# A change to a kernel

A Trainium2 kernel in Tile. Each change is traced through the code before it is run; then its result is given, and at the end why.

## The inputs

From the reference program:

~~~python
D_MODEL = 1024
BATCH = 1
SEQ = 512
DEPTH = 1
N_META = 16
CHUNK = 128
PAD = CHUNK - N_META
RET_HEADS = 4
RET_DK = D_MODEL // RET_HEADS
RET_DV = 2 * RET_DK
SB_HEADS = D_MODEL // 64
SB_DH = 64
D_FF = -(-8 * D_MODEL // (3 * 256)) * 256
ROPE_BASE = 10000.0
NORM_EPS = 1e-6
GN_EPS = 1e-5
PROJ_SPLIT = (
    RET_HEADS * RET_DK,
    RET_HEADS * RET_DK,
    RET_HEADS * RET_DV,
    RET_HEADS * RET_DV,
    SB_HEADS * SB_DH,
    SB_HEADS * SB_DH,
    SB_HEADS * SB_DH,
    D_MODEL,
    D_MODEL,
)
PROJ_WIDTH = sum(PROJ_SPLIT)
HEAD_DIM = 64
MIX_WIDTH = D_MODEL
W_A = MIX_WIDTH // 2
W_B = MIX_WIDTH - W_A
N_HEADS_A = W_A // HEAD_DIM
N_HEADS_B = W_B // HEAD_DIM
CONV_A_WIDTH = 3
CONV_B_WIDTH = 31
IN_PROJ_WIDTH = 3 * W_A + 2 * W_B
D_FF_2 = ((8 * D_MODEL // 3 + 255) // 256) * 256
RMS_EPS = 1e-6
LN_EPS = 1e-5
_drawn_inputs = setup_inputs
def setup_inputs(seed=0):
    out = dict(first_inputs(seed))
    for name, value in second_inputs(seed + 1).items():
        if name != "x":
            out[name + "_2"] = value
    return out
def setup_inputs(seed=0):
    import zlib
    import numpy as np
    out = dict(_drawn_inputs(seed))
    spreads = {}
    factors = {'norm_mix_post': 2.669,
     'norm_ffn_pre': 2.716,
     'norm_ffn_post': 12.965,
     'conv_b_bias_2': 43.416,
     'ln_b_gain_2': 155.24,
     'ln_b_bias_2': 200.0,
     'pre_mix_norm_2': 4.566,
     'post_mix_norm_2': 15.38,
     'pre_ffn_norm_2': 3.675,
     'post_ffn_norm_2': 17.784,
     'meta_tokens_2': 2.678}
    for name, (base, spread) in spreads.items():
        noise = np.random.default_rng([zlib.crc32(name.encode()), seed]).standard_normal(out[name].shape)
        drawn = base * np.exp(spread * noise) if base else spread * noise
        out[name] = __import__('jax').numpy.asarray(drawn.astype(out[name].dtype))
    for name, factor in factors.items():
        out[name] = (out[name] * factor).astype(out[name].dtype)
    return out
~~~

## The kernel

This version passes the check below. Parts that the changes do not touch are left out, as marked.

~~~python
from contextlib import ExitStack
import numpy as np
import concourse.bass as bass
import concourse.tile as tile
from concourse import mybir
from concourse.masks import make_identity
F32 = mybir.dt.float32
F32R = mybir.dt.float32r
BF16 = mybir.dt.bfloat16
AF = mybir.ActivationFunctionType
ALU = mybir.AluOpType
PSUM = bass.MemoryType.PSUM
D = 1024
T = 512
NM = 16
L = T + NM
H_R = 4
# ... lines 18 to 23 stand in the diff
    return ("B", name, r0, nk, c0, ncol)
def _feat(name, c0):
# ... lines 26 to 37 stand in the diff
        if m < 8:
            p.append(_feat("w_in", GB + 128 * m))
    for h in range(H_R):
        for base in (RQ, RK):
            for d in range(2):
                p.append(_feat("w_in", base + 256 * h + 128 * d))
        if h > 0:
            for mm in range(4):
                p.append(("R", "w_ret_out", 512 * (h - 1), mm))
        for base in (RV, RG):
            for b in range(2):
                for kk in range(2):
                    p.append(_blk("w_in", 512 * kk, 4, base + 512 * h + 256 * b, 256))
    for mm in range(4):
        p += [_feat("w_in", GA + 256 * mm), _feat("w_in", GA + 256 * mm + 128)]
        p.append(("R", "w_ret_out", 512 * (H_R - 1), mm))
    for k in range(8):
        p.append(_blk("w_out", 128 * k, 1, 0, 1024))
    for f in range(FT):
        p.append(_feat("w_ffn_in", 128 * f))
        p.append(_feat("w_ffn_in", 2816 + 128 * f))
    for hf in range(2):
        for kk in range(11):
            p.append(_blk("w_ffn_out", 256 * kk, 2, 512 * hf, 512))
    for i in range(4):
        p.append(_feat("w_in_2", 1536 + 128 * i))
        p.append(_feat("w_in_2", 2048 + 128 * i))
    for i in range(4):
        p.append(_feat("w_in_2", 512 + 128 * i))
        p.append(_feat("w_in_2", 1024 + 128 * i))
        p.append(_feat("w_in_2", 128 * i))
    for k in range(8):
        p.append(_blk("w_out_2", 128 * k, 1, 0, 1024))
    for f in range(FT):
        p.append(_feat("w_gate_2", 128 * f))
        p.append(_feat("w_up_2", 128 * f))
    for hf in range(2):
        for kk in range(11):
            p.append(_blk("w_down_2", 256 * kk, 2, 512 * hf, 512))
    return p
def pack_weights(inputs, plan):
    out = np.empty((len(plan), 128, 1024), np.float32)
    for i, s in enumerate(plan):
        w = inputs[s[1]][0]
        if s[0] == "B":
            _, _, r0, nk, c0, ncol = s
            a = w[r0:r0 + 128 * nk, c0:c0 + ncol].reshape(nk, 128, ncol).transpose(1, 0, 2)
        else:
            _, _, r0, mm = s
            a = w[r0:r0 + 512, 256 * mm:256 * mm + 256].reshape(4, 128, 2, 128).transpose(1, 2, 0, 3)
        out[i] = a.reshape(128, 1024)
    return out
def shape_constants():
    half = D // H_R // 2
    inv = np.float32(10000.0) ** (-np.arange(half, dtype=np.float32) / np.float32(half))
    ang = (np.arange(L, dtype=np.float32)[None, :] * inv.astype(np.float32)[:, None]).astype(np.float32)
    rot = np.stack([np.cos(ang.astype(np.float64)), np.sin(ang.astype(np.float64))], 1).astype(np.float32)
# ... lines 95 to 99 left out
    s = np.arange(NM)[None, :, None]
    decm = np.exp(log_g * (t + NM - s)) * scale
    mask = np.where(np.arange(128)[None, :] >= np.arange(128)[:, None], -1e30, 0.0)
    return rot, dec.astype(np.float32), decm.astype(np.float32), mask.astype(np.float32)
class Order:
    def __init__(self):
        self.now, self.n, self.tasks = 0.0, 0, []
        self.clock, self.ready = {}, {}
    def op(self, engine, cost, outs, ins):
# ... lines 109 to 115 stand in the diff
        self.now += self.left(*tiles)
    def spawn(self, gen, delay=0.0):
        t = [self.now + delay, self.n, gen, False]
        self.n += 1
        self.tasks.append(t)
        return t
    def later(self, delay, fn):
        def gen():
            fn()
            return
            yield
        return self.spawn(gen(), delay)
    def _next(self):
        return min((t for t in self.tasks), key=lambda t: (t[0], t[1]), default=None)
    def tick(self):
        while True:
            t = self._next()
            if t is None or t[0] > self.now:
                return
            self._advance(t)
    def _advance(self, t):
        try:
            d = next(t[2])
            t[0] = self.now + max(d, 1.0)
# ... lines 140 to 142 left out
    def until(self, cond):
        while not cond():
            t = self._next()
            self.now = max(self.now, t[0])
            self._advance(t)
    def done(self, t):
        self.until(lambda: t[3])
class Engine:
    def __init__(self, engine, order, name):
        self.engine, self.order, self.name = engine, order, name
    def cost(self, op, out, ins, kw):
        n = 1
# ... lines 155 to 161 stand in the diff
        if self.name == "pool":
            return 470.0 if op == "tensor_tensor" else 60.0 + 0.5 * n
        sb = [x for x in ins if x.tensor.space != PSUM]
        m = max([n] + [int(np.prod(x.shape[1:])) for x in ins])
        if op in ("tensor_copy", "tensor_scalar") and len(sb) == len(ins):
            return 70.0 + 0.52 * m
        return 70.0 + 1.04 * m + (60.0 if op == "scalar_tensor_tensor" and len(sb) == len(ins) else 0.0)
    def __getattr__(self, op):
        f = getattr(self.engine, op)
# ... lines 171 to 178 left out
class Stream:
    def __init__(self, sync, act, vec, order, raw, pool_hi, pool_lo, src, plan, load_ahead):
        self.sync, self.act, self.vec, self.order, self.raw, self.pools, self.src, self.plan = sync, act, vec, order, raw, (pool_hi, pool_lo), src, plan
        self.load_ahead = load_ahead
        self.n_raw = self.n_split = self.n_got = 0
        self.raws, self.parts, self.place = {}, {}, {}
    def load(self, upto):
        while self.n_raw < min(upto, len(self.plan)):
            t = self.raw.tile([128, 1024], F32, tag="wr", name="wr")
            self.sync.dma_start(out=t, in_=self.src[self.n_raw])
            self.raws[self.n_raw] = t
            self.n_raw += 1
    def split(self, upto, wait=True):
        while self.n_split < min(upto, len(self.plan)):
            self.load(self.n_split + 1)
            n = self.n_split
            raw = self.raws.pop(n)
            pools = self.place.get(n, self.pools)
            hi = pools[0].tile([128, 1024], F32R, tag="wh", name="wh")
            lo = pools[1].tile([128, 1024], F32R, tag="wl", name="wl")
            self.act.activation(hi, raw, AF.Copy)
            def low(hi=hi, lo=lo, raw=raw):
                self.vec.tensor_tensor(lo, raw, hi.bitcast(F32), op=ALU.subtract)
            if wait:
                low()
            self.parts[n] = (hi, lo, None if wait else self.order.later(self.order.left(hi) - 100.0, low))
            self.n_split += 1
    def ahead(self, n):
        self.split(self.n_got + n, wait=False)
    def get(self, spec, ahead=2):
        assert self.plan[self.n_got] == spec, (self.plan[self.n_got], spec)
        self.split(self.n_got + 1)
        hi, lo, t = self.parts.pop(self.n_got)
        if t and not t[3]:
            self.order.tasks.remove(t)
            next(t[2], None)
            t[3] = True
        self.split(self.n_got + 1 + ahead, wait=False)
        self.load(self.n_split + self.load_ahead)
        self.n_got += 1
        self.order.need(hi)
        return hi, lo
def body(tc, io, plan):
    nc = tc.nc
    with ExitStack() as ctx:
        pers = ctx.enter_context(tc.tile_pool(name="pers", bufs=1))
        rawp = ctx.enter_context(tc.tile_pool(name="rawp", bufs=3))
        whp = ctx.enter_context(tc.tile_pool(name="whp", bufs=4))
        wlp = ctx.enter_context(tc.tile_pool(name="wlp", bufs=4))
        gpool = ctx.enter_context(tc.tile_pool(name="gpool", bufs=2))
        stat = ctx.enter_context(tc.tile_pool(name="stat", bufs=8))
        ctx.enter_context(tc.manual_schedule())
        od = Order()
        act, vec, pool, sync = (Engine(x, od, n) for x, n in (
            (nc.scalar, "act"), (nc.vector, "vec"), (nc.gpsimd, "pool"), (nc.sync, "dma")))
        ws = Stream(sync, act, vec, od, rawp, whp, wlp, io["w"], plan, 2)
        A = slice(None)
        def cs(c0, n):
# ... lines 237 to 243 stand in the diff
        def mm3(out, a, b, start, stop):
            mm(out, a[0], b[0], start, False)
            mm(out, a[0], b[1], False, False)
# ... lines 247 to 252 stand in the diff
        def split(hi, lo, src):
            act.activation(hi, src, AF.Copy)
            vec.tensor_tensor(lo, src, hi.bitcast(F32), op=ALU.subtract)
        def load_g(i):
            g = gpool.tile([128, 1024], F32, tag="g", name="g")
            sync.dma_start(out=g, in_=io["g"][i])
            return g
        def small(tag, n=1):
            return stat.tile([128, n], F32, tag=tag, name=tag)
        def rstd_var(v, P=128):
            r = small("rstd")
            pool.tensor_tensor(r[:P], v, mhalf[:P], op=ALU.pow)
            return r[:P]
        def rstd(ssq, n, eps, P=128):
            v = small("var")
            vec.tensor_scalar(v[:P], ssq, 1.0 / n, eps, op0=ALU.mult, op1=ALU.add)
            return rstd_var(v[:P], P)
        def add_ss(a, b, P=128):
            s = small("ssum")
            vec.tensor_tensor(s[:P], a, b, op=ALU.add)
            return s[:P]
        def to_hT(hn, P, col0, pspool, tag, extra=None):
            for hf in range(2):
                ps = pspool.tile([128, 512], F32, tag=tag, name="ps_t")
                v = ps.rearrange("p (k t) -> p k t", k=4)[:, :, 0:P]
                for k in range(4):
                    transpose(v[:, k, :], hn[:P, cs(512 * hf + 128 * k, 128)])
                ks = cs(4 * hf, 4)
                hi, lo = hT_hi[:, ks, cs(col0, P)], hT_lo[:, ks, cs(col0, P)]
                split(hi, lo, v)
                if extra is not None:
                    vec.tensor_copy(extra[:, ks, 0:P], hi.bitcast(F32))
                    vec.tensor_copy(extra[:, ks, 32:32 + P], lo.bitcast(F32))
        def pre_norm(x, P, g, col0, work, pspool, tag="t", extra=None):
            hn = work.tile([128, 1024], F32, tag="hn", name="hn", bufs=2)
            ss = []
            for hf in range(2):
                s = small("ssq%d" % hf)
                act.activation(hn[:P, cs(512 * hf, 512)], x[:, cs(512 * hf, 512)], AF.Square, accum_out=s[:P])
                ss.append(s[:P])
            r = rstd(add_ss(ss[0], ss[1], P), 1024, 1e-6, P)
            yield od.left(r) - 300.0
            for hf in range(2):
                c = cs(512 * hf, 512)
                vec.scalar_tensor_tensor(hn[:P, c], x[:, c], r, g[:P, c], op0=ALU.mult, op1=ALU.mult)
            yield od.left(hn) - 600.0
            to_hT(hn, P, col0, pspool, tag, extra)
# ... lines 300 to 304 left out
        def finish(c, first, src, t, g, dst, then):
# ... lines 306 to 309 left out
            yield od.left(r) - 300.0
            for i, p in enumerate((first[0], t)):
                d = dst[:, cs(512 * i, 512)]
                vec.scalar_tensor_tensor(d, p, r, d, op0=ALU.mult, op1=ALU.add)
            yield from then(c)
        def featT(w, outs, act, nk=8):
            wv = [x.rearrange("p (k c) -> p k c", c=128) for x in w]
            for ps, c0, n in outs:
                for k in range(nk):
                    od.tick()
                    mm3(ps, pr(wv, A, k, A), pr(act, A, k, cs(c0, n)), k == 0, k == nk - 1)
        def xfeat(spec, P, act=None, act0=NM):
            w = ws.get(spec)
            ps = P.tile([128, 512], F32, tag="mm", name="ps_x")
            featT(w, [(ps, act0, T)], act or hT)
            return ps
        def lfeat(spec, P):
            w = ws.get(spec)
            ps = [P.tile([128, 512], F32, tag="mm", name="ps_l") for _ in range(2)]
            featT(w, [(ps[0][:, 0:HALF], 0, HALF), (ps[1][:, 0:HALF], HALF, HALF)], hT)
            return [x[:, 0:HALF] for x in ps]
        def zeroed(tp, shape, n):
            ts = [tp.tile(shape, F32R, name="st%d" % i, tag="st%d_%d" % (i, shape[1])) for i in range(n)]
            for t in ts:
                pool.memset(t.bitcast(F32), 0.0)
            return ts
        def stack(t, hi2, lo, src):
# ... lines 337 to 356 stand in the diff
                    wk = pr(w[k // 4], A, k % 4, A)
                    if k:
                        mm(ps[0:16, 0:256], mst[:, k, 0:16], wk[1], False, False)
                    mm(ps[0:48, 0:256], mst[:, k, :], wk[0], k == 0, k == 7)
                    if not k:
                        mm(ps[0:16, 0:256], mst[:, k, 0:16], wk[1], False, False)
                ma = mwork.tile([16, 256], F32, tag="ma", name="ma")
                act.activation(ma, ps[32:48, 0:256], AF.Copy)
                mb = mwork.tile([16, 256], F32, tag="mb", name="mb")
                vec.tensor_tensor(mb, ma, ps[0:16, 0:256], op=ALU.add)
                emit_m(mb)
        mixer1 = ExitStack()
        mwork = mixer1.enter_context(tc.tile_pool(name="mwork", bufs=1))
        mst = mixer1.enter_context(tc.tile_pool(name="mstp", bufs=1)).tile([128, 8, 48], F32R, name="mst")
# ... lines 371 to 380 stand in the diff
        ident = pers.tile([128, 128], F32, name="ident")
        make_identity(nc, ident)
        mhalf = pers.tile([128, 1], F32, name="mhalf")
        pool.memset(mhalf, -0.5)
        pool.memset(mst.bitcast(F32), 0.0)
        hT_hi = pers.tile([128, 8, L], F32R, name="hT_hi")
        hT_lo = pers.tile([128, 8, L], F32R, name="hT_lo")
        hT = (hT_hi, hT_lo)
        ysb_stack = ExitStack()
        ysb, sgb, sgp = [], {}, []
        def open_ysb():
            p = ysb_stack.enter_context(tc.tile_pool(name="ysbp", bufs=1, side="right"))
            ysb.extend([p.tile([128, 8, 512], F32R, name="ysb_hi"), p.tile([128, 8, 512], F32R, name="ysb_lo")])
            sgp.append(ysb_stack.enter_context(tc.tile_pool(name="sgp", bufs=4, side="right")))
        def gate_b(m, pool):
            ps = xfeat(_feat("w_in", GB + 128 * m), pool)
            sgb[m] = sgp[0].tile([128, 512], F32, tag="sgb", name="sgb")
# ... lines 398 to 424 stand in the diff
                rows = cs(64 * hh, 64)
                W = NM + 128 * (i + 1)
                be = S.tile([128, L], F32, tag="be", name="be", bufs=4)
                om = S.tile([128, L + 2], F32, tag="om", name="om", bufs=2)
                for a0, a1 in ([(0, W)] if W <= 512 else [(HALF, L), (0, HALF)]):
                    z = PZ.tile([128, 512], F32, tag="z", name="z")
                    zz = z[:, 0:a1 - a0]
                    mm(zz, q[hh][:, cs(128 * i, 128)], k[hh][:, a0:a1], True, False)
                    if a1 == W:
                        mm(z[:, W - 128 - a0:W - a0], identb, maskb, False, False)
                    mm(zz, q[hh][rows, cs(128 * i, 128)], klo[rows, a0:a1], False, True)
# ... lines 436 to 442 left out
            def stage_b(hd, i, be):
                if i == 0:
                    st["aT"] = [S.tile([128, 1920], F32R, tag=n, name=n) for n in ("aT_hi", "aT_lo")]
                    st["tm"] = P.tile([128, 512], F32, tag="tm", name="tm")
                aT, tm = st["aT"], st["tm"]
                tr = P.tile([128, 512], F32, tag="tr", name="tr")
                for j in range(i + 1):
                    transpose(tr[:, cs(128 * j, 128)], be[:, cs(NM + 128 * j, 128)])
                transpose(tm[0:16, cs(128 * i, 128)], be[:, 0:NM])
                n = i + 1
                d = [x[:, 128 * i:128 * i + 384 * n].rearrange("p (j c) -> p j c", c=384)[:, :, 0:128] for x in aT]
                split(d[0], d[1], tr[:, 0:128 * n].rearrange("p (j c) -> p j c", c=128))
                if i == 3:
                    stack(aMs[hd % 2], 32, 64, tm[0:16, :])
# ... lines 457 to 472 stand in the diff
                y2 = st["y2"]
                act.activation(y2[rows], av[64:128], AF.Copy)
                vec.tensor_tensor(y2[rows], y2[rows], av[0:64], op=ALU.add)
                if hh == 1:
                    split(ysb[0][:, p], ysb[1][:, p], y2)
                st["heads"] = hd + 1
            def stick(spacing):
                units = [(hd, i) for hd in range(16) for i in range(4)]
                na, nb, started, bes = 0, 0, -1e9, {}
                free = {"z": 0.0, "tr": 0.0, "av": 0.0}
                heads = []
                while st["heads"] < 16:
                    if heads and od.left(*heads[0][1:]) == 0.0 and free["av"] <= od.now:
                        hd, aT = heads[0][0], heads.pop(0)[1:3]
                        stage_c(hd, aT)
                        free["av"] = od.clock["vec"] + 100.0
                    elif nb < na and od.left(bes[nb]) == 0.0 and free["tr"] <= od.now and len(heads) < 2:
# ... lines 490 to 492 left out
                        if i == 3:
                            heads.append((hd, st["aT"][0], st["aT"][1], aMs[hd % 2]))
                        nb += 1
                    elif (na < len(units) and na - nb < 4 and units[na][0] // 2 in qkv and started + spacing <= od.now
                          and free["z"] <= od.now):
                        started = od.now
                        bes[na] = stage_a(*units[na])
                        free["z"] = od.clock["act"] + 100.0
                        na += 1
                    yield 150.0
            maskf = SC.tile([128, 128], F32, name="maskf")
            sync.dma_start(out=maskf, in_=io["mask"])
            maskb = SC.tile([128, 128], BF16, name="maskb")
            vec.tensor_copy(maskb, maskf)
# ... lines 507 to 523 stand in the diff
                    a, b = cs(64 * n, 64), cs(64 - 64 * n, 64)
                    act.activation(q[n][a], ps[a], AF.Copy)
                    vec.tensor_tensor(q[n][b], ps[a], q[n][a].bitcast(F32), op=ALU.subtract)
                k = [S.tile([128, L], F32R, tag="sk%d" % n, name="sk") for n in range(2)]
                klo = S.tile([128, L], F32R, tag="sklo", name="sklo")
                for i, ps in enumerate(lfeat(_feat("w_in", SK + 128 * p), P2)):
                    for n in range(2):
                        a, b, c = cs(64 * n, 64), cs(64 - 64 * n, 64), cs(HALF * i, HALF)
                        act.activation(k[n][a, c], ps[a], AF.Copy)
# ... lines 533 to 540 stand in the diff
        macc = mixer1.enter_context(tc.tile_pool(name="macc", bufs=1))
        msb = macc.tile([128, 8, 512], F32, name="msb")
        with tc.tile_pool(name="BP", bufs=4, space=PSUM) as BP:
            for m in range(8):
                ps = xfeat(_feat("w_sb_out", 128 * m), BP, act=ysb, act0=0)
                vec.tensor_tensor(msb[:, m], sgb.pop(m), ps, op=ALU.mult)
                if m < 4:
# ... lines 548 to 557 left out
        rot = R.tile([128, 2, L], F32, name="rot")
        sync.dma_start(out=rot, in_=io["rot"])
        cos, sin = rot[:, 0], rot[:, 1]
        rvm, sM = zeroed(R, [80, 512], 2)
        off = [0, 512, 896, 1152]
        def rotate(ps1, ps2, dst, c0, s0, n):
# ... lines 564 to 569 left out
            act.activation(dst[0][:, 0, cs(s0, n)], ts[0], AF.Copy)
            vec.tensor_tensor(ts[2], ts[2], ts[3], op=ALU.add)
            act.activation(dst[0][:, 1, cs(s0, n)], ts[2], AF.Copy)
# ... lines 573 to 575 left out
        def scores(q, k, sT, dec, decm):
            for j in (0, 1, 2, 3, -1):
                t0, r = max(j, 0) * 128, (16 if j < 0 else 128)
                k0 = 0 if j < 0 else NM + 128 * j
                n = T - t0
                ps = R2.tile([128, 512], F32, tag="s", name="ps_s")
                for d in range(2):
                    mm3(ps[0:r, 0:n], pr(k, A, d, cs(k0, r)), pr(q, A, d, slice(t0, T)), d == 0, d == 1)
                tA = R.tile([128, 512], F32, tag="tA", name="ts", bufs=6)
                vec.tensor_tensor(tA[0:r, 0:n], ps[0:r, 0:n], (decm if j < 0 else dec)[0:r, 0:n], op=ALU.mult)
                if j < 0:
                    stack(sM, 32, 64, tA[0:16])
                else:
                    split(sT[0][:, cs(off[j], n)], sT[1][:, cs(off[j], n)], tA[:, 0:n])
                yield max(2500.0, od.left(ps))
        def outputs(sT, v, y):
            for i in range(4):
                ps = R2.tile([128, 512], F32, tag="y", name="ps_y", bufs=2)
                for j in range(i + 1):
                    mm3(ps, pr(sT, A, cs(off[j] + 128 * (i - j), 128)), pr(v, A, j, A), j == 0, False)
                mm(ps, sM[:, cs(128 * i, 128)], rvm, False, True)
# ... lines 597 to 601 left out
                yield od.left(r)
                vec.tensor_scalar(y[:, i], ps, mv[:, 0:1], r, op0=ALU.subtract, op1=ALU.mult)
                yield 300.0
        def turn(y):
            for c in range(4):
# ... lines 607 to 609 left out
                split(yT[0][:, :, cs(128 * c, 128)], yT[1][:, :, cs(128 * c, 128)],
                      ps.rearrange("p (e t) -> p e t", e=4))
                yield max(1500.0, od.left(yT[1]))
        def ret_out(h, mm_, then):
            w = [x.rearrange("p (m k c) -> p m k c", m=2, k=4) for x in ws.get(("R", "w_ret_out", 512 * h, mm_))]
            for m2 in range(2):
                ps = RP.tile([128, 512], F32, tag="mm", name="ps_r")
                for e in range(4):
                    od.tick()
                    mm3(ps, pr(w, A, m2, e, A), pr(yT, A, e, A), e == 0, e == 3)
                then(2 * mm_ + m2, ps)
        def ret_first(m, ps):
            act.activation(ret[:, m], ps, AF.Copy)
# ... lines 623 to 625 left out
        for h in range(H_R):
            dec = R.tile([128, T], F32, tag="dec", name="dec")
            sync.dma_start(out=dec, in_=io["dec"][h])
            decm = R.tile([16, T], F32, tag="decm", name="decm")
            sync.dma_start(out=decm, in_=io["decm"][h])
            q = [R.tile([128, 2, T], F32R, tag="qk", name="rq", bufs=4) for _ in range(2)]
            k = [R.tile([128, 2, L], F32R, tag="qk", name="rk", bufs=4) for _ in range(2)]
            ps1 = xfeat(_feat("w_in", RQ + 256 * h), RP)
            ps2 = xfeat(_feat("w_in", RQ + 256 * h + 128), RP)
            rotate(ps1, ps2, q, NM, 0, T)
            ps1 = lfeat(_feat("w_in", RK + 256 * h), RP)
            ps2 = lfeat(_feat("w_in", RK + 256 * h + 128), RP)
            for i in range(2):
                rotate(ps1[i], ps2[i], k, HALF * i, HALF * i, HALF)
            if h > 0:
                od.done(turned)
# ... lines 642 to 645 left out
            scored = od.spawn(scores(q, k, sT, dec, decm), od.left(k[1]))
            for b in range(2):
                bs = cs(256 * b, 256)
                nat_block(RV + 512 * h + 256 * b,
                          lambda c, ps: split(v[0][:, c, bs], v[1][:, c, bs], ps),
                          lambda m: stack(rvm[:, bs], 64, 32, m), RP)
            od.done(scored)
            y = R.tile([128, 4, 512], F32, tag="y", name="y")
            made = od.spawn(outputs(sT, v, y), od.left(sT[1], sM, v[1]))
# ... lines 655 to 665 left out
            for b in range(2):
                bs = cs(256 * b, 256)
                nat_block(RG + 512 * h + 256 * b, emit_g, None, RP)
                if b == 0:
                    od.done(made)
                    for f in gates:
                        f()
            turned = od.spawn(turn(y), od.left(y))
        def gate_a(m):
            ps = xfeat(_feat("w_in", GA + 128 * m), RP)
# ... lines 676 to 678 left out
        od.done(turned)
# ... lines 680 to 686 left out
        for c in range(4):
            sync.dma_start(out=h_res[:, c], in_=io["x"][128 * c:128 * c + 128])
        def ret_last(m, ps):
# ... lines 690 to 693 left out
            split(mT[0][:, m], mT[1][:, m], t)
# ... lines 695 to 702 left out
        P = ctx.enter_context(tc.tile_pool(name="P", bufs=6, space=PSUM))
# ... lines 704 to 706 left out
        def settle():
            while late:
                od.done(late.pop(0))
            while closers:
                closers.pop(0)()
        def run_tiles(tiles, first, between={}):
            def prep(n):
                spec, wide, post = tiles[n]
                w = ws.get(spec, min(2, 3 - n) if n < first else 2)
                if wide:
                    ps = [P.tile([128, 512], F32, tag="mm", name="ps")[:, 0:HALF] for _ in range(2)]
                    return w, ps, [(ps[0], 0, HALF), (ps[1], HALF, HALF)]
                ps = P.tile([128, 512], F32, tag="mm", name="ps")
                return w, ps, [(ps[:, 0:256], NM, 256), (ps[:, 256:512], NM + 256, 256)]
            while len(late) > 2:
                od.done(late.pop(0))
# ... lines 723 to 727 left out
            for n in range(first):
                featT(st[n][0], st[n][2][1:2], hT)
                tiles[n][2](st[n][1])
                ws.ahead(min(n + 1, 2))
            for n in range(first, len(tiles)):
# ... lines 733 to 735 left out
                if not tiles[n][1]:
                    outs = [(ps, NM, T)]
                featT(w, outs, hT)
                tiles[n][2](ps)
        def norm_next(g):
            def then(c):
                yield from pre_norm(h_res[:, c], 128, g, NM + 128 * c, NW, PT)
            return then
        def out_proj(name, act, gi_post, gi_pre, first, ready=None, before=None):
            gpost, gpre = load_g(gi_post), load_g(gi_pre)
            kept = 4 if ready else ws.n_split - ws.n_got
            with tc.tile_pool(name="OW", bufs=8 - kept) as OW:
                for k in range(kept, 8):
                    ws.place[ws.n_got + k] = (OW, OW)
                w, ps, pn, done = [], {}, {}, {}
                k1 = 4 if ready else 8
                def open_ps(c):
                    for hf in range(2):
                        ps[c, hf] = P.tile([128, 512], F32, tag="mm", name="ps_o")
                def step(c, hf, k):
                    od.tick()
                    mm3(ps[c, hf], pr(act, A, k, cs(128 * c, 128)), pr(w[k], A, cs(512 * hf, 512)), k == 0, k == 7)
                def close(c, hf):
                    if hf == 0:
                        pn[c] = NW.tile([128, 1024], F32, tag="pn", name="pn")
                        done[c] = half(ps[c, 0], gpost, pn[c][:, 0:512])
                    else:
                        late.append(od.spawn(finish(c, done[c], ps[c, 1], pn[c][:, 512:1024], gpost, h_res[:, c],
# ... lines 764 to 767 left out
                for k in range(k1):
                    w.append(ws.get(_blk(name, 128 * k, 1, 0, 1024), 1))
                    if before:
                        before(k)
                    for c in range(first):
                        step(c, 0, k), step(c, 1, k)
                for k in range(k1, 8):
                    w.append(ws.get(_blk(name, 128 * k, 1, 0, 1024), 4 - kept if k == 7 else 1))
                for c in range(4):
                    if ready:
                        ready(c)
# ... lines 779 to 782 left out
                    elif c >= first:
                        open_ps(c)
                    for hf in range(2):
                        for k in range(0 if c >= first and not ready else k1, 8):
                            step(c, hf, k)
                        close(c, hf)
                    if ready and c == 2:
                        ws.ahead(2)
# ... lines 791 to 797 stand in the diff
                if "fi" not in hold:
                    hold["fi"] = fi.enter_context(tc.tile_pool(name="FI", bufs=4, side="right"))
                return hold["fi"].tile([128, 512], F32, tag="ff", name="ff")
            def on_a(f):
                def post(ps):
                    sa = ftile()
                    act.activation(sa, ps, AF.Silu)
                    hold[f] = sa
                return post
            def on_b(f):
                def post(ps):
                    gt = ftile()
                    vec.tensor_tensor(gt, hold.pop(f), ps, op=ALU.mult)
                    act.activation(gT[0][:, f], gt, AF.Copy)
                    od.later(1300.0, lambda: vec.tensor_tensor(gT[1][:, f], gt, gT[0][:, f].bitcast(F32), op=ALU.subtract))
                return post
            tiles = []
            for f in range(FT):
# ... lines 816 to 819 left out
            then = then()
            f0 = []
            for hf in range(2):
                ps = [P.tile([128, 512], F32, tag="mm", name="ps_o") for _ in range(4)]
                end = 11 - (tail if hf else 0)
                def step(c, kk, w):
                    for k2 in range(2):
                        od.tick()
                        k = 2 * kk + k2
                        mm3(ps[c], pr(gT, A, k, cs(128 * c, 128)), pr(w, A, cs(512 * k2, 512)), k == 0, k == 21)
                for kk in range(end):
                    w = ws.get(_blk(names[2], 256 * kk, 2, 512 * hf, 512), 2 if kk < end - 1 else 1)
                    for c in range(4):
                        step(c, kk, w)
                w = [ws.get(_blk(names[2], 256 * kk, 2, 512 * hf, 512), 1) for kk in range(end, 11)]
                for c in range(4):
                    for kk in range(end, 11):
                        step(c, kk, w[kk - end])
                    if hf == 0:
                        f0.append(half(ps[c], gpost, ftile()))
                    else:
                        pn = NW.tile([128, 1024], F32, tag="pn", name="pn")
                        late.append(od.spawn(finish(c, f0[c], ps[c], pn[:, 0:512], gpost, h_res[:, c], then)))
# ... lines 843 to 847 left out
        def to_block2():
            g = load_g(4)
            xm = NW.tile([128, 1024], F32, tag="pn", name="xm")
            sync.dma_start(out=xm[:NM], in_=io["meta2"])
            od.spawn(pre_norm(xm[:NM], NM, g, 0, NW, PT), 20000.0)
            return norm_next(g)
        ffn((lambda f: _feat("w_ffn_in", 128 * f), lambda f: _feat("w_ffn_in", 2816 + 128 * f), "w_ffn_out"), 3, to_block2)
# ... lines 855 to 860 left out
        sync.dma_start(out=cp, in_=io["cp"])
        gpad = M.tile([128, 4, 14 + L], F32, name="gpad")
# ... lines 863 to 878 left out
        def conv_chain(i):
            js = [j for j in range(31) if j not in on_pe.get(i, ())]
            chains[i] = [(lambda j=j, n=n: conv_tap(i, j, i not in on_pe and n == 0)) for n, j in enumerate(js[:-halved])]
# ... lines 882 to 884 left out
        def conv_b():
            last = None
            parts = [chains] + ends
            while conv["part"] < 3:
                while od.clock["vec"] < od.now + 800.0 and conv["part"] < 3:
                    now = parts[conv["part"]]
                    c = [i for i in now if i != last] or list(now)
# ... lines 892 to 894 left out
                    elif c:
                        i = max(c, key=lambda i: len(now[i]))
                        now[i].pop(0)()
                        last = i
                        if not now[i]:
                            del now[i]
                    else:
                        break
                    if not now and not conv["open"]:
                        conv["part"] += 1
                yield 100.0
        def diagonals():
            DG = dg.enter_context(tc.tile_pool(name="DG", bufs=1, side="right"))
            for i, js in on_pe.items():
                gh[i] = [DG.tile([128, 14 + L], F32R, name=n, tag=n + str(i)) for n in ("g_hi", "g_lo")]
                diag[i] = [DG.tile([128, len(js), 128], F32R, name=n, tag=n + str(i)) for n in ("dg_hi", "dg_lo")]
            for i, js in on_pe.items():
                wt = [DG.tile([128, 31], F32R, name=n, tag=n + str(i)) for n in ("wt_hi", "wt_lo")]
                act.activation(wt[0], cp[:, i, 3:34], AF.Copy)
                vec.tensor_tensor(wt[1], cp[:, i, 3:34], wt[0].bitcast(F32), op=ALU.subtract)
                for n, j in enumerate(js):
                    for d, w in zip(diag[i], wt):
                        act.activation(d[:, n], ident, AF.Copy, scale=w[:, j:j + 1].bitcast(F32))
                    yield 600.0
        def conv_pe(i):
            def run():
                ps = P.tile([128, 512], F32, tag="mm", name="ps_c")
# ... lines 922 to 1005 left out
        tiles = []
# ... lines 1007 to 1040 left out
def kernel(**inputs):
# ... lines 1042 to 1058 left out
    io = {k[3:]: nc.dram_tensor(k, a.shape, mybir.dt.from_np(a.dtype), kind="ExternalInput").ap() for k, a in arrays.items()}
    io["out"] = nc.dram_tensor("out_0_dram", (T, D), F32, kind="ExternalOutput").ap()
# ... lines 1061 to 1064 left out
~~~

## The check

Each version is built for the chip and then run in the instruction-level simulator with its race detector on. The run must end, and the outputs must be finite and agree with the reference within bounds. A version can fail by a data race, a semaphore race, a deadlock, NaN or inf, wrong values, a read of memory that it has not written, or a refusal by the build. The simulator fills memory that was never written with NaN and refuses most reads of bytes that still belong to an earlier tile. Tile gives a tile its slot at its first write; tiles of one tag take their slots in the order in which the code first writes them, while other ready work may be reordered; a deadlock over slots is found when the kernel is built.

## Change 1, to the kernel above

~~~diff
--- before.py
+++ after.py
@@ -18,6 +18,7 @@
 FT = 22
 HALF = L // 2
 RQ, RK, RV, RG, SQ, SK, SV, GA, GB = 0, 1024, 2048, 4096, 6144, 7168, 8192, 9216, 10240
+PARTWISE = ("hT_", "Y_", "mT_", "yT_", "ysb_", "gg_", "z_", "v_", "st0", "st1", "hn")
 G_NAMES = ["norm_mix_pre", "norm_mix_post", "norm_ffn_pre", "norm_ffn_post",
            "pre_mix_norm_2", "post_mix_norm_2", "pre_ffn_norm_2", "post_ffn_norm_2"]
 def _blk(name, r0, nk, c0, ncol):
@@ -26,12 +27,13 @@
     return _blk(name, 0, 8, c0, 128)
 def make_plan():
     p = []
-    for q in range(4):
-        for kk in range(2):
-            p.append(_blk("w_in", 512 * kk, 4, SV + 256 * q, 256))
-        for pr in (2 * q, 2 * q + 1):
-            p.append(_feat("w_in", SQ + 128 * pr))
-            p.append(_feat("w_in", SK + 128 * pr))
+    for kk in range(2):
+        p.append(_blk("w_in", 512 * kk, 4, SV, 256))
+    for pr in range(8):
+        if 1 <= pr < 7:
+            p.append(_feat("w_in", SV + 128 * (pr + 1)))
+        p.append(_feat("w_in", SQ + 128 * pr))
+        p.append(_feat("w_in", SK + 128 * pr))
     for m in range(12):
         if m >= 4:
             p.append(_feat("w_sb_out", 128 * (m - 4)))
@@ -109,7 +111,7 @@
         t = max([self.clock.get(engine, 0.0)] + [self.ready.get(x.tensor.name, 0.0) + 130.0 for x in ins]) + cost
         self.clock[engine] = t
         for x in outs:
-            self.ready[x.tensor.name] = t
+            self.ready[x.tensor.name] = t + (2200.0 if engine == "dma" else 0.0)
     def left(self, *tiles):
         return max(0.0, max(self.ready.get(x.tensor.name, 0.0) for x in tiles) + 100.0 - self.now)
     def need(self, *tiles):
@@ -155,7 +157,7 @@
         for d in out.shape[1:]:
             n *= d
         if self.name == "dma":
-            return 500.0 + n * out.shape[0] * 4 / 380.0
+            return n * out.shape[0] * 4 / 380.0
         if self.name == "act":
             extra = sum(100.0 for k in ("accum_out", "scale", "bias") if hasattr(kw.get(k), "tensor"))
             return 60.0 + 0.9 * n + extra
@@ -237,7 +239,12 @@
             return slice(c0, c0 + n)
         def pr(x, *idx):
             return (x[0][idx], x[1][idx])
+        def stall(*xs):
+            for x in xs:
+                if not x.tensor.name.startswith(PARTWISE):
+                    od.now = max(od.now, od.ready.get(x.tensor.name, 0.0) + 100.0)
         def mm(out, a, b, start, stop):
+            stall(a, b)
             nc.tensor.matmul(out, lhsT=a, rhs=b, start=start, stop=stop)
             od.now += max(107.0, out.shape[-1] / 2.38)
             od.ready[out.tensor.name] = od.now
@@ -247,6 +254,7 @@
             mm(out, a[1], b[0], False, stop)
         def transpose(out, x):
             p = x.shape[0]
+            stall(x)
             nc.tensor.transpose(out, x, ident[:p, :p])
             od.now += 107.0
             od.ready[out.tensor.name] = od.now
@@ -337,20 +345,22 @@
             act.activation(t[0:16], src, AF.Copy)
             act.activation(t[hi2:hi2 + 16], src, AF.Copy)
             vec.tensor_tensor(t[lo:lo + 16], src, t[0:16].bitcast(F32), op=ALU.subtract)
-        def nat_block(base, emit_x, emit_m, P, then=None):
+        def nat_block(base, emit_x, emit_m, P, before=None, ahead=2):
             w = []
             for kk in range(2):
-                c = ws.get(_blk("w_in", 512 * kk, 4, base, 256))
+                c = ws.get(_blk("w_in", 512 * kk, 4, base, 256), ahead)
                 w.append([x.rearrange("p (k c) -> p k c", c=256) for x in c])
             for c in range(4):
+                if before:
+                    before(c)
                 ps = P.tile([128, 512], F32, tag="mm", name="ps_n")
                 for k in range(8):
                     od.tick()
                     mm3(ps[:, 0:256], pr(hT, A, k, cs(NM + 128 * c, 128)), pr(w[k // 4], A, k % 4, A), k == 0, k == 7)
-                if then:
-                    then(c)
                 emit_x(c, ps[:, 0:256])
             if emit_m is not None:
+                if before:
+                    before(4)
                 ps = P.tile([128, 512], F32, tag="mm", name="ps_m")
                 for k in range(8):
                     od.tick()
@@ -371,10 +381,12 @@
         front = ExitStack()
         F = front.enter_context(tc.tile_pool(name="F", bufs=1, side="right"))
         x0 = [F.tile([128, 1024], F32, tag="xin%d" % c, name="xin") for c in range(5)]
-        sync.dma_start(out=x0[0], in_=io["x"][0:128])
+        for hf in range(2):
+            sync.dma_start(out=x0[0][:, cs(512 * hf, 512)], in_=io["x"][0:128, cs(512 * hf, 512)])
         g = load_g(0)
+        ws.load(1)
+        sync.dma_start(out=x0[1], in_=io["x"][128:256])
         ws.load(2)
-        sync.dma_start(out=x0[1], in_=io["x"][128:256])
         sync.dma_start(out=x0[2], in_=io["x"][256:384])
         sync.dma_start(out=x0[3], in_=io["x"][384:512])
         sync.dma_start(out=x0[4][:NM], in_=io["meta"])
@@ -398,27 +410,25 @@
             act.activation(sgb[m], ps, AF.Sigmoid)
         with tc.tile_pool(name="S", bufs=2) as S, tc.tile_pool(name="SC", bufs=1) as SC, \
                 tc.tile_pool(name="SP", bufs=1, space=PSUM) as P, tc.tile_pool(name="SZ", bufs=2, space=PSUM) as PZ, tc.tile_pool(name="SP2", bufs=3, space=PSUM) as P2:
-            vms, aMs = zeroed(SC, [80, 256], 2), zeroed(SC, [80, 512], 2)
+            vms, aMs = zeroed(SC, [80, 128], 4), zeroed(SC, [80, 512], 2)
             qkv, st = {}, {"heads": 0}
-            norms = []
+            norms, there = [], {}
+            def first_norm(c):
+                P_ = 128 if c < 4 else NM
+                yield from pre_norm(x0[c][:P_], P_, g, NM + 128 * c if c < 4 else 0, F, PZ, "z", extra=mst if c == 4 else None)
+                there[c] = od.ready[hT_lo.tensor.name] + 100.0
             for c in range(5):
-                P_ = 128 if c < 4 else NM
-                norms.append(pre_norm(x0[c][:P_], P_, g, NM + 128 * c if c < 4 else 0, F, PZ, "z", extra=mst if c == 4 else None))
-            def rest(n):
-                for _ in norms[n]:
-                    pass
+                norms.append(od.spawn(first_norm(c), od.left(x0[c])))
+            for n in range(2):
+                od.spawn(iter(lambda n=n: ws.split(n + 1, False) or 0.0, 0.0), od.left(ws.raws[n]))
             def first_norms(c):
-                rest(c + 1)
-                if c < 3:
-                    next(norms[c + 2])
-                else:
+                od.done(norms[c])
+                od.now = max(od.now, there[c])
+                if c == 4:
                     front.close()
                     open_ysb()
-            next(norms[0])
-            ws.split(1)
-            rest(0)
-            ws.split(2)
-            next(norms[1])
+                    ws.ahead(2)
+            od.until(lambda: ws.n_split == 2)
             def stage_a(hd, i):
                 p, hh = hd // 2, hd % 2
                 q, k, klo, _, _ = qkv[p]
@@ -457,16 +467,15 @@
             def stage_c(hd, aT):
                 p, hh = hd // 2, hd % 2
                 _, _, _, v, vm = qkv[p]
-                vh = 2 * (p % 2) + hh
                 rows = cs(64 * hh, 64)
                 av = P.tile([128, 512], F32, tag="av", name="av")
                 def high(j):
-                    mm(av[:, 128 * j:], v[:, j, vh].rearrange("p a e -> p (a e)"), aT[0][:, 512 * j:384 * j + 512],
+                    mm(av[:, 128 * j:], v[:, j, hh].rearrange("p a e -> p (a e)"), aT[0][:, 512 * j:384 * j + 512],
                        j == 0, j == 3)
                 def low(j):
-                    mm(av[0:64, 128 * j:], v[:, j, vh, 0], aT[1][:, 512 * j:384 * j + 512], False, False)
+                    mm(av[0:64, 128 * j:], v[:, j, hh, 0], aT[1][:, 512 * j:384 * j + 512], False, False)
                 high(0), low(0), high(1), low(1), high(2), low(2), low(3)
-                mm(av[0:64], vm[:, cs(64 * vh, 64)], aMs[hh], False, False)
+                mm(av[0:64], vm[:, cs(64 * hh, 64)], aMs[hh], False, False)
                 high(3)
                 if hh == 0:
                     st["y2"] = S.tile([128, T], F32, tag="y2", name="y2", bufs=1)
@@ -507,17 +516,37 @@
             identb = SC.tile([128, 128], BF16, name="identb")
             vec.tensor_copy(identb, ident)
             stick_task = od.spawn(stick(2100.0))
-            v = vm = None
+            vs = {}
+            def v_tile(p):
+                vs[p] = S.tile([128, 4, 2, 2, 64], F32R, tag="v", name="v", bufs=3), vms[p % 4]
+                return vs[p]
+            def turn_v(p, vT):
+                v, vm = v_tile(p)
+                ps = P2.tile([128, 512], F32, tag="mm", name="ps_v")
+                for j in range(4):
+                    transpose(ps[:, cs(128 * j, 128)], vT[:, cs(NM + 128 * j, 128)])
+                split(v[:, :, :, 0, :], v[:, :, :, 1, :], ps.rearrange("p (j h e) -> p j h e", j=4, h=2))
+                ps = P2.tile([128, 512], F32, tag="mm", name="ps_v")
+                transpose(ps[0:NM, 0:128], vT[:, 0:NM])
+                stack(vm, 64, 32, ps[0:NM, 0:128])
             for p in range(8):
                 if p >= 2:
                     od.until(lambda: st["heads"] >= 2 * (p - 1))
-                if p % 2 == 0:
-                    v = S.tile([128, 4, 4, 2, 64], F32R, tag="v", name="v")
-                    vm = vms[p // 2 % 2]
-                    def emit_x(c, ps, v=v):
-                        s = ps.rearrange("p (h e) -> p h e", h=4)
-                        split(v[:, c, :, 0, :], v[:, c, :, 1, :], s)
-                    nat_block(SV + 128 * p, emit_x, lambda m: stack(vm, 64, 32, m), P2, None if p else first_norms)
+                if p == 0:
+                    v_tile(0), v_tile(1)
+                    def emit_x(c, ps):
+                        for n in range(2):
+                            s = ps[:, cs(128 * n, 128)].rearrange("p (h e) -> p h e", h=2)
+                            split(vs[n][0][:, c, :, 0, :], vs[n][0][:, c, :, 1, :], s)
+                    def emit_m(m):
+                        for n in range(2):
+                            stack(vs[n][1], 64, 32, m[:, cs(128 * n, 128)])
+                    nat_block(SV, emit_x, emit_m, P2, first_norms, 0)
+                elif p < 7:
+                    vT = S.tile([128, L], F32, tag="vT", name="vT", bufs=1)
+                    for i, ps in enumerate(lfeat(_feat("w_in", SV + 128 * (p + 1)), P2)):
+                        act.activation(vT[:, cs(HALF * i, HALF)], ps, AF.Copy)
+                    turning = od.later(od.left(vT), lambda p=p, vT=vT: turn_v(p + 1, vT))
                 ps = xfeat(_feat("w_in", SQ + 128 * p), P2)
                 q = [S.tile([128, T], F32R, tag="sq%d" % n, name="sq") for n in range(2)]
                 for n in range(2):
@@ -533,8 +562,9 @@
                         vec.tensor_tensor(klo[a, c], ps[a], k[n][a, c].bitcast(F32), op=ALU.subtract)
                 for n in range(2):
                     vec.tensor_copy(k[n][cs(64 - 64 * n, 64)], k[n][cs(64 * n, 64)].bitcast(F32))
-                od.later(od.left(q[0], q[1], k[0], k[1], klo, v, vm),
-                         lambda p=p, x=(q, k, klo, v, vm): qkv.__setitem__(p, x))
+                if 1 <= p < 7:
+                    od.done(turning)
+                od.later(od.left(q[0], q[1], k[0], k[1], klo), lambda p=p, x=(q, k, klo) + vs[p]: qkv.__setitem__(p, x))
             for m in range(4):
                 gate_b(m, P2)
             od.done(stick_task)
@@ -791,7 +821,7 @@
         def ffn(names, gi_post, then, tail=3):
             G = ExitStack()
             gp = G.enter_context(tc.tile_pool(name="G", bufs=1))
-            gT = (gp.tile([128, FT, 512], F32R, name="g_hi"), gp.tile([128, FT, 512], F32R, name="g_lo"))
+            gT = (gp.tile([128, FT, 512], F32R, name="gg_hi"), gp.tile([128, FT, 512], F32R, name="gg_lo"))
             fi = ExitStack()
             hold = {}
             def ftile():
~~~

### Trace

1. Hunks in order.
- `PARTWISE`: name prefixes for the cost model.
- `make_plan`: two SV blocks (256 columns), then per pair a `_feat` of SV + 128(pr+1) for pr 1..6, SQ, SK.
- `Order.op`, `Engine.cost`, `stall` in `mm` and `transpose`: modelled time only, which moves issue order.
- `nat_block`: `then` becomes `before`, called ahead of each chunk and with 4 ahead of the meta matmuls; new `ahead`.
- Front loads: `x0[0]` in two column halves; `ws.load(1)`, then `ws.load(2)`.
- `vms` becomes four [80,128] tiles; norms become spawned tasks; two split tasks; `first_norms` closes F, opens ysb.
- `stage_c`: index `vh` becomes `hh`.
- Pair loop: tag "v" [128,4,2,2,64] with 3 slots, tag "vT" with 1 slot, `turn_v` on P2 tag "mm" (3 banks).
- qkv publication no longer delays on v, vm; `od.done(turning)` added.
- `gT` renamed `gg_hi`, `gg_lo`.

2. Does the plan match the gets? p=0: two blocks at SV, SQ, SK. p=1: SV+256, SQ+128, SK+128. p=6: SV+896, SQ, SK. p=7: SQ, SK only. The plan emits exactly this. Columns: the block covers SV..SV+255, pairs 0 and 1; `_feat` SV+128(p+1) covers pairs 2..7. All 1024 columns are reached.

3. Split tasks. `od.left(ws.raws[n])` for n=0,1 is evaluated at spawn, after `ws.load(2)` and before any tick, so both keys exist. `ws.split` returns None, `or 0.0` gives the sentinel, the iterator stops after one call. The StopIteration branch of `_advance` is left out; `later` ends its generator the same way. If task 1 ran first, `split(2)` would cover both and task 0 would do nothing. `od.until(n_split == 2)` ends. With `ahead=0` the first `get` finishes a pending `low` itself, then `split(n_got + 1, wait=False)` adds nothing. `load(n_split + 2)` = 4 raws: raw 0 is already read by its issued split, so 3 "wr" slots suffice.

4. Who writes hT before the first read? `before(c)` runs `od.done(norms[c])`, which issues `to_hT` for columns 16+128c.. before the mm3 of chunk c reads `cs(NM + 128 * c, 128)`. `before(4)` completes norm 4, filling columns 0..15 and `mst[:, ks, 0:16]`, `[32:48]` ahead of the `ps_m` matmuls. `lfeat` reads all 528 columns later still.

5. Interleaved norms and "hn" (2 slots): could three be live with the third write blocking ACT? The dma clock plus 2200: `x0[0]` ready at about 3580, `x0[1]` 7720, `x0[2]` 10480, `x0[3]` 11860, `x0[4]` 12030. Norm 0 starts at 3680 with ACT waiting for nothing beyond x; its vec step needs g (about 4960); it ends near 7000. Norm 1 runs 7820 to about 11000. Norms 2, 3, 4 start at 10580, 11960, 12130. A norm spans two squares (about 620 each), rstd (about 900), two vec ops (about 660 each), about 2600 to its `to_hT`. So norm 2 would end near 13200 or later, while norm 4 would start at 12130: three live tiles, hn2, hn3, hn4.

6. Does that block? hn4's first write (ACT Square) needs hn2's slot, released after hn2's transposes on PE. Those need the vec scalar_tensor_tensor of norm 2, which needs `r` from Pool and vec `rstd`, all issued in norm 2's first segment, before norm 4's Square. The vec ops and the transposes do not wait on ACT work issued after the blocked Square, provided the "z" slot is free. `to_hT` reads hn in two halves with two "z" tiles; PZ has 2 slots, so both halves transpose without a split of their own. Those two slots are held by norm 1's z tiles, whose splits were issued earlier than norm 4's Square (norm 1 is done at `before(1)`, and its end near 11000 precedes 12130). Is vec blocked first? Norm 4's `add_ss` on vec waits for its Squares and is issued in the same segment. If norm 2's scalar_tensor_tensor is issued after it, the vec queue holds a cycle: add_ss(4) waits Square(4), waits hn2 release, waits transposes(2), waits stt(2) behind add_ss(4). The Trainium skill, "PSUM — Partial Sum Buffer", states that the ScalarE and VectorE queues are strict FIFO, so the issue time of stt(2) decides.

7. Timing of stt(2). Norm 2 starts no earlier than 10580. ACT then may carry norm 1's splits (two of 521) and `emit_x` work. With ACT free: squares end 10480+130+620 = 11230 and 11850; add_ss about 12050; tensor_scalar 12250; pow 12850; resume at 12850+100−300 = 12650. That is later than 12130 at face value. Tasks advance only at ticks, but chunk 0's mm3 loop ticks every 321 and `od.done` advances by earliest time, so norm 4's first segment (due 12130) is taken before norm 2's resume (12650 or later). If `od.now` had jumped, norm 2 would start later and resume later still, while norm 4's due time stays fixed.

8. Check of the due times. DMA costs, n·rows·4/380: halves 690 each (1380), g 1380 (2760), raw0 (4140), x1 (5520), raw1 (6900), x2 (8280), x3 (9660), meta 172 (9832). Adding 2300 gives 10580, 11960, 12132, as used. The wrapper that feeds `op` is left out. Issue order on vec: add_ss(2), add_ss(3), add_ss(4), then stt(2), since 12650 > 12132.

9. Which slot does hn4 take? At Square(4) the code has written hn0..hn3; hn0, hn1 are releasable, hn2 and hn3 hold both slots. hn3's stt is later yet. Under `tc.manual_schedule()` the `Order` class sets issue order. Even so the stated rule is that same-tag tiles are first written in code order while other ready work may be reordered: stt(2) is ready work once `r` exists and does not depend on Square(4). Slots come at first write, so a scheduler that waits for a free slot can place stt(2) and the transposes ahead. Whether `manual_schedule` forbids this is not in the printed lines. The kernel's elaborate ordering suggests program order is kept, which makes the cycle real. The removed code kept at most one norm open: `rest(c + 1)` came before `next(norms[c + 2])`.

10. "v" slots: v(p+1) is written in iteration p after `heads >= 2(p-1)`, so `stage_c` of pair p−2 is issued; three slots hold. `vms[(p+1)%4]` was last read by pair p−3. Closed by the `od.until` line.

11. `turn_v` takes P2 banks during `xfeat` or `lfeat`: spawned at `od.left(vT)`, about 1000 later, inside `xfeat`; two transient banks beside one open. Delayed into `lfeat` it would recycle one spare bank, freed by ACT and vec readers already issued. Transposed layout (j, h, e) matches `v[:, j, hh]`. `stack` reads one PSUM and one SBUF input on vec, which is legal; `transpose` of [128,16] gives [16,128].

12. Weighing. Plan, indices, v and PSUM slots close. The one open fault is three "hn" tiles on two slots, with add_ss(4) issued on vec before stt(2); it rests on modelled times with a margin of about 500 and on program order being kept. Forecast: a slot deadlock at build. If the builder reorders, the version passes.

Verdict before the run: it deadlocks (chance of passing: 42 in 100).

### Result

The version deadlocked.

~~~text
DeadlockException: Deadlock detected!
Tile wr_462 (needed by I-463, InstDMACopy from kernel.py::179) is waiting for a slot of tag 'wr' (without tag= or offset=, a tile's tag is its name) of pool 'rawp' (bufs=3); all of that tag's slots are held by wr_192, wr_194, wr_457.
Tile hn_237 (needed by I-239, InstActivation from kernel.py::179) is waiting for a slot of tag 'hn' (without tag= or offset=, a tile's tag is its name) of pool 'F' (bufs=2); all of that tag's slots are held by hn_198, hn_223.
If the tiles on a line above must be live at the same time, raise bufs= for their tag or give some of them another tag.
  line 1091, in kernel: with tile.TileContext(nc) as tc:
~~~

## Trying a fix

Steps 5 to 9 found it: `hn_198`, `hn_223` and `hn_237` are norms 2, 3 and 4, and I-239 is norm 4's first Square. The `wr` line follows: `wr_192` and `wr_194`, raws 2 and 3, await splits behind I-239 on ACT. Pool `F` needs a third `hn` slot.

~~~diff
--- before.py
+++ after.py
@@ -292,6 +292,6 @@
                     vec.tensor_copy(extra[:, ks, 0:P], hi.bitcast(F32))
                     vec.tensor_copy(extra[:, ks, 32:32 + P], lo.bitcast(F32))
-        def pre_norm(x, P, g, col0, work, pspool, tag="t", extra=None):
-            hn = work.tile([128, 1024], F32, tag="hn", name="hn", bufs=2)
+        def pre_norm(x, P, g, col0, work, pspool, tag="t", extra=None, bufs=2):
+            hn = work.tile([128, 1024], F32, tag="hn", name="hn", bufs=bufs)
             ss = []
             for hf in range(2):
@@ -416,5 +416,5 @@
             def first_norm(c):
                 P_ = 128 if c < 4 else NM
-                yield from pre_norm(x0[c][:P_], P_, g, NM + 128 * c if c < 4 else 0, F, PZ, "z", extra=mst if c == 4 else None)
+                yield from pre_norm(x0[c][:P_], P_, g, NM + 128 * c if c < 4 else 0, F, PZ, "z", extra=mst if c == 4 else None, bufs=3)
                 there[c] = od.ready[hT_lo.tensor.name] + 100.0
             for c in range(5):
~~~

Norm 4 can take the slot that norm 1 leaves, since norm 1's transposes fit the 14 numbers between norm 2's first segment and `hn_223`. The ACT queue then reaches the splits of raws 2 and 3. Pool `F` grows from 28 to 32 KiB per partition, below the 40 KiB of `ysb` and `sgb` that replace it on that side. Later norms keep two slots. The remaining risk is a second fault in the pair loop that this deadlock hid. Chance of passing: 84 in 100.

The patched version passed the check.

The run confirms that a third `hn` slot cures the fault for the check; the patched version was not run on a chip. All five spawned norms stay, and only 4 KiB per partition is given up. The forecast's "norm 1's transposes fit the 14 numbers" is a misreading. By the cost model, the loop over chunk 0 issues twelve matmuls there, and a tick among them issues norm 1's two `scalar_tensor_tensor` ops. Those ops, issued ahead of norm 4's `add_ss`, let norm 1's slot free.

## Why change 1 failed

The rule that decides is the slot rule that the check states: a tile waits at its first write for a free slot of its tag. The Trainium skill, "PSUM — Partial Sum Buffer", adds that the ScalarE and VectorE queues are strict FIFO. So in a kernel that fixes its own issue order, where an op that leads to the release stands in a queue behind work that waits for that release, the release never comes.

Before the change two slots sufficed, because `rest(c + 1)` issued a norm to its end before `next(norms[c + 2])` opened another.

On a chip. The build stops while the instructions are being ordered, so no program exists and nothing reaches a chip.

The trace in hindsight. Step 6 found the cycle, and steps 7 and 8 decided it with 12650 against 12132.

Step 5, "about 2600 to its `to_hT`", is false: even with the engines free, the resume falls near 13800 for a start at 10580, about 3200. Step 5's norm 0, which "ends near 7000", is false too: its `to_hT` only begins near 6900, and its eight transposes carry it to about 7770. Step 7, "ticks every 321", is false: three matmuls at 256/2.38 give 323.

Step 5's end of norm 1 at "about 11000" and step 6's claim that norm 1's splits "were issued earlier than norm 4's Square" are false by the cost model. Norm 1's first segment queues behind norm 0's splits and the first weight split, so it reaches `to_hT` no earlier than about 12300, after norm 4 falls due. None of these errors alters the order of norm 4's `add_ss` and norm 2's `scalar_tensor_tensor`. Three slots still suffice, because norm 1's transposes stand on TensorE and not behind the waiting Square.

The result settles step 9's doubt: the builder did not move norm 2's `scalar_tensor_tensor` ahead. Step 3's count of three `wr` slots stands, since the patched version passed with `bufs=3` in `rawp`.

Steps 3 and 8 rested on left-out lines, and step 9's "program order is kept" was a guess.

To carry over. When hand-sequenced generators become timed tasks in a kernel that fixes its own issue order, count how many tiles of each tag are open at once against `bufs`. Then check whether the ops that release a slot are issued behind work that waits for that slot.
